# A change to a kernel

A Trainium2 kernel in Tile. Each change is traced through the code before it is run; then its result is given, and at the end why.

## The inputs

From the reference program:

~~~python
D_MODEL = 2048
BATCH = 1
SEQ = 256
DEPTH = 1
SGU_GROUPS = 8
SGU_WIDTH = 1024
SGU_GROUP_DIM = SGU_WIDTH // SGU_GROUPS
CHUNK = 128
DIFF_HEADS = 8
DIFF_HEAD_DIM = 64
DIFF_V_DIM = 2 * DIFF_HEAD_DIM
DIFF_QK_WIDTH = DIFF_HEADS * 2 * DIFF_HEAD_DIM
DIFF_WIDTH = DIFF_HEADS * DIFF_V_DIM
Q_BLOCK = 128
N_BRANCHES = 2
IN_COLS = 2 * SGU_WIDTH + 2 * DIFF_QK_WIDTH + DIFF_WIDTH + N_BRANCHES * D_MODEL
N_GROUPS = 4
EXPERTS_PER_GROUP = 4
N_EXPERTS = N_GROUPS * EXPERTS_PER_GROUP
EXPERT_FF = 512
TOP_K_IN_GROUP = 2
RMS_EPS = 1e-6
LN_EPS = 1e-5
kernel_name = "hybrid_sgu_diffattn_hmoe_encoder"
_drawn_inputs = setup_inputs
def setup_inputs(seed: int = 0) -> dict:
    key = jax.random.key(seed)
    ks = jax.random.split(key, 24)
    f32 = jnp.float32
    def nrm(k, shape, scale):
        return jax.random.normal(k, shape, f32) * scale
    L, D = DEPTH, D_MODEL
    return {
        "x": nrm(ks[0], (BATCH, SEQ, D), 1.0),
        "norm1_g": 1.0 + nrm(ks[1], (L, D), 0.02),
        "w_in": nrm(ks[2], (L, D, IN_COLS), D ** -0.5),
        "b_gate": nrm(ks[3], (L, N_BRANCHES, D), 0.02),
        "sgu_ln_g": 1.0 + nrm(ks[4], (L, SGU_WIDTH), 0.02),
        "sgu_ln_b": nrm(ks[5], (L, SGU_WIDTH), 0.02),
        "sgu_w": nrm(ks[6], (L, SGU_GROUPS, CHUNK, CHUNK), CHUNK ** -0.5),
        "sgu_b": 1.0 + nrm(ks[7], (L, SGU_GROUPS, CHUNK), 0.02),
        "lam_q1": nrm(ks[8], (L, DIFF_HEAD_DIM), 0.1),
        "lam_k1": nrm(ks[9], (L, DIFF_HEAD_DIM), 0.1),
        "lam_q2": nrm(ks[10], (L, DIFF_HEAD_DIM), 0.1),
        "lam_k2": nrm(ks[11], (L, DIFF_HEAD_DIM), 0.1),
        "diff_norm_g": 1.0 + nrm(ks[12], (L, DIFF_V_DIM), 0.02),
        "w_proj_a": nrm(ks[13], (L, SGU_WIDTH, D), SGU_WIDTH ** -0.5),
        "w_proj_b": nrm(ks[14], (L, DIFF_WIDTH, D), DIFF_WIDTH ** -0.5),
        "w_out": nrm(ks[15], (L, D, D), D ** -0.5),
        "norm2_g": 1.0 + nrm(ks[16], (L, D), 0.02),
        "router_g_w": nrm(ks[17], (L, D, N_GROUPS), D ** -0.5),
        "router_g_b": nrm(ks[18], (L, N_GROUPS), 0.01),
        "router_e_w": nrm(ks[19], (L, D, N_EXPERTS), D ** -0.5),
        "router_e_b": nrm(ks[20], (L, N_EXPERTS), 0.01),
        "w1": nrm(ks[21], (L, N_EXPERTS, D, EXPERT_FF), D ** -0.5),
        "w3": nrm(ks[22], (L, N_EXPERTS, D, EXPERT_FF), D ** -0.5),
        "w2": nrm(ks[23], (L, N_EXPERTS, EXPERT_FF, D), EXPERT_FF ** -0.5),
        "final_g": 1.0 + nrm(jax.random.fold_in(key, 99), (D,), 0.02),
    }
def setup_inputs(seed=0):
    import zlib
    import numpy as np
    out = dict(_drawn_inputs(seed))
    spreads = {}
    factors = {'b_gate': 5.726,
     'sgu_ln_g': 25.725,
     'sgu_ln_b': 25.371,
     'sgu_b': 23.414,
     'lam_k1': 12.298,
     'lam_q2': 4.567,
     'diff_norm_g': 24.237,
     'router_g_b': 23.279,
     'router_e_b': 42.534,
     'final_g': 8.104,
     'norm2_g': 8.0}
    for name, (base, spread) in spreads.items():
        noise = np.random.default_rng([zlib.crc32(name.encode()), seed]).standard_normal(out[name].shape)
        drawn = base * np.exp(spread * noise) if base else spread * noise
        out[name] = __import__('jax').numpy.asarray(drawn.astype(out[name].dtype))
    for name, factor in factors.items():
        out[name] = (out[name] * factor).astype(out[name].dtype)
    return out
~~~

## The kernel

This version passes the check below. Parts that the changes do not touch are left out, as marked.

~~~python
import math
from collections import deque
from contextlib import ExitStack
import concourse.bass as bass
import concourse.tile as tile
from concourse import mybir
from concourse._compat import with_exitstack
F32 = mybir.dt.float32
F32R = mybir.dt.float32r
BF16 = mybir.dt.bfloat16
I32 = mybir.dt.int32
AF = mybir.ActivationFunctionType
OP = mybir.AluOpType
AX = mybir.AxisListType.X
D = 2048
S = 256
NK = D // 128
HEADS = 8
NG = 4
NE = 16
CAP = 64
LAM_INIT = 0.8 - 0.6
N_SLOTS = 27
N_RING = 3
class Slots:
    def __init__(self, pool, n):
        self.pool, self.idle, self.count = pool, deque(range(n)), 0
    def take(self, dtype=F32, oldest=False):
        i = self.idle.popleft() if oldest else self.idle.pop()
        self.count += 1
        t = self.pool.tile([128, 2048], dtype, name=f"slot{i}_{self.count}", tag=f"slot{i}")
        return t, i
    def give(self, *slots):
        for s in slots:
            self.idle.append(s[1])
class Stream:
    def __init__(self, nc, slots, blocks):
        self.nc, self.slots = nc, slots
        self.blocks = iter(blocks)
        self.ring = [slots.take(F32R) for _ in range(N_RING)]
        self.turn = 0
    def whole(self):
        s = self.slots.take(oldest=True)
        self.nc.sync.dma_start(s[0], next(self.blocks))
        self.slots.give(s)
        return s[0]
    def parts(self, ahead=None, fine=False):
        nc = self.nc
        s = self.slots.take(oldest=True)
        block = next(self.blocks)
        if ahead is None:
            nc.sync.dma_start(s[0], block)
        self.slots.give(s)
        out = []
        for k in (0, 2):
            both = self.ring[self.turn % N_RING][0]
            self.turn += 1
            hi, lo = both[:, :1024], both[:, 1024:]
            if ahead is not None:
                ahead(k)
            step = 512 if fine else 1024
            for d in range(0, 1024, step):
                w, h, l = s[0][:, k * 512 + d:k * 512 + d + step], hi[:, d:d + step], lo[:, d:d + step]
                if ahead is not None:
                    nc.sync.dma_start(w, block[:, k * 512 + d:k * 512 + d + step])
                nc.scalar.copy(h, w)
                nc.vector.tensor_tensor(l, w, h.bitcast(F32), op=OP.subtract)
            out += [(k + i, hi[:, i * 512:i * 512 + 512], lo[:, i * 512:i * 512 + 512]) for i in range(2)]
        return out
    def done_with_parts(self):
        self.slots.give(*self.ring[1:])
        return self.ring[0]
@with_exitstack
def encoder(ctx, tc, A, out, stop=None):
    nc = tc.nc
    V, SC, PE, GP = nc.vector, nc.scalar, nc.tensor, nc.gpsimd
    consts = ctx.enter_context(tc.tile_pool(name="consts", bufs=1))
    slot_pool = ctx.enter_context(tc.tile_pool(name="slots", bufs=1))
    work = ctx.enter_context(tc.tile_pool(name="work", bufs=2))
    tiny = ctx.enter_context(tc.tile_pool(name="tiny", bufs=4))
    dram = ctx.enter_context(tc.tile_pool(name="dram", bufs=1, space=bass.MemoryType.DRAM))
    psum = ctx.enter_context(tc.tile_pool(name="psum", bufs=2, space=bass.MemoryType.PSUM))
    slots = Slots(slot_pool, N_SLOTS)
    def acc(name="acc"):
        return psum.tile([128, 1024], F32, name=name, tag="acc", bufs=2)
    def bank(name="bank"):
        return psum.tile([128, 512], F32, name=name, tag="bank", bufs=4)
    def wk(dtype=F32, name="wk"):
        return work.tile([128, 512], dtype, name=name, tag="wk")
    def small(shape, name, dtype=F32, bufs=2):
        return tiny.tile(shape, dtype, name=name, bufs=bufs)
    def rows(ap, n, parts=128):
        return bass.AP(tensor=ap.tensor, offset=ap.offset, ap=[[0, parts], [1, n]])
    def rsqrt(dst, src):
        GP.tensor_tensor(dst, src, mhalf[:, 0:1].to_broadcast(list(src.shape)), op=OP.pow)
    def split(hi, lo, src):
        SC.copy(hi, src)
        V.tensor_tensor(lo, src, hi.bitcast(F32), op=OP.subtract)
    w_in, pa, pb, w_out, w13, w2 = (A[n] for n in ("w_in", "w_proj_a", "w_proj_b", "w_out", "w13", "w2"))
    blocks = []
    def flat(ap):
        names = "abcd"[:len(ap.shape) - 1]
        return ap.rearrange(f"p {' '.join(names)} -> p ({' '.join(names)})")
    def add(ap):
        blocks.extend(flat(ap[i]) for i in range(ap.shape[0]))
# ... lines 106 to 113 left out
    OUT_ORDER = (0, 0), (0, 1), (1, 0), (1, 1), (0, 2), (0, 3), (1, 2), (1, 3)
# ... lines 115 to 123 left out
    stream = Stream(nc, slots, blocks)
    early = slots.take()
    early_used = [0]
    def part(buffer, shape, at):
        n = math.prod(shape)
        v = buffer[:, at[0]:at[0] + n]
        at[0] += n
        names = "abcd"[:len(shape)]
        return v if len(shape) == 1 else v.rearrange(f"p ({' '.join(names)}) -> p {' '.join(names)}",
                                                     **dict(zip(names, shape)))
    def early_tile(shape):
        return part(early[0], shape, early_used)
    dead, dead_used = early_tile((1280,)), [0]
    def dead_tile(shape):
        return part(dead, shape, dead_used)
    dist = dead_tile((2, S))
# ... lines 140 to 143 left out
    g2 = consts.tile([128, NK], F32, name="g2")
    hTh = [slots.take(F32R), slots.take(F32R)]
    hTl = [slots.take(F32R), slots.take(F32R)]
    mhalf = consts.tile([128, 1], F32, name="mhalf")
    GP.memset(mhalf, -0.5)
    eps = consts.tile([128, 1], F32, name="eps")
    V.memset(eps, 1e-6)
    most = consts.tile([128, 1], I32, name="most")
    SC.activation(most.bitcast(F32), eps, AF.Square)
    ones_r = consts.tile([128, 128], F32R, name="ones")
    ones = ones_r.bitcast(F32)
    ident = consts.tile([128, 128], F32, name="ident")
    jp = wk(name="jp")[:, :128]
    GP.iota(jp, pattern=[[1, 128]], base=0, channel_multiplier=-1, allow_small_or_imprecise_dtypes=True)
    V.tensor_scalar(ones_r, jp, 0.0, 1.0, op0=OP.mult, op1=OP.add)
    V.tensor_scalar(ident, jp, 0.0, None, op0=OP.is_equal)
    before, all1 = (early_tile((64,)).bitcast(BF16) for _ in range(2))
    V.tensor_scalar(before, jp, 0.0, None, op0=OP.is_gt)
    V.memset(all1, 1.0)
    quarters = early_tile((32,))
# ... lines 164 to 171 left out
    rcol = consts.tile([128, 2], F32, name="rcol")
    def x_in(c):
        half = xT[c // 4][0][:, c % 4 * 512:c % 4 * 512 + 512]
        nc.sync.dma_start(half, A["xT"].rearrange("p k t -> p (k t)")[:, c * 512:(c + 1) * 512])
        for k in range(2 * c, 2 * c + 2):
            i, kk = divmod(k, 8)
            SC.activation(hh[i][:, kk], xv[i][:, kk], AF.Copy, scale=g1[:, k:k + 1])
            V.scalar_tensor_tensor(hl[i][:, kk], xv[i][:, kk], g1[:, k:k + 1], hh[i][:, kk].bitcast(F32),
                                   op0=OP.mult, op1=OP.subtract)
    def x_norm():
        total = xT[0][0][:, :512]
        for c in range(8):
            sq = xT[c // 4][0][:, c % 4 * 512:c % 4 * 512 + 512]
            SC.activation(sq, sq, AF.Square)
            if c:
                V.tensor_tensor(total, total, sq, op=OP.add)
        ssq = bank("ssq")
        PE.matmul(ssq, ones, total, start=True, stop=True)
        slots.give(*xT)
        SC.copy(rb, ssq[:, :S])
        V.tensor_tensor(rb, rb, ssq[:, S:], op=OP.add)
        SC.activation(rb, rb, AF.Sqrt, scale=1.0 / D, bias=eps)
        V.reciprocal(rb, rb)
        rp = bank("rp")
        for t in range(2):
            PE.matmul(rp[:, t:t + 1], rb[0:1, t * 128:(t + 1) * 128], ones[0:1, 0:1], start=t == 0, stop=t == 1,
                      skip_group_check=True)
        V.tensor_copy(rcol, rp[:, :2])
    def cols_group(xh, xl, nk, n_blocks, first_of_all=False):
        ps = acc()
        for b in range(n_blocks):
            for k, wh, wl in stream.parts((lambda k: x_in(2 * b + k // 2)) if first_of_all else None, first_of_all and b == 0):
                kk = b * 4 + k
                a, al = xh[kk // 8][:, kk % 8], xl[kk // 8][:, kk % 8]
                for w, v, first in ((wh, a, True), (wh, al, False), (wl, a, False)):
                    for j in range(4):
                        PE.matmul(ps[:, j * S:(j + 1) * S], w[:, j * 128:(j + 1) * 128], v,
                                  start=kk == 0 and first and j % 2 == 0,
                                  stop=kk == nk - 1 and w is wl and j % 2 == 1, skip_group_check=True)
        if first_of_all:
            x_norm()
        return ps.rearrange("p (j t) -> p j t", j=4)
    def toks_block(ps, xh, xl, b, nb):
        for k, wh, wl in stream.parts():
            kk = b * 4 + k
            a, al = xh[kk // 8][:, kk % 8], xl[kk // 8][:, kk % 8]
            steps = [(v, w, t) for v, w in ((a, wh), (a, wl), (al, wh)) for t in range(2)]
            if kk == nb * 4 - 1:
                steps.sort(key=lambda s: s[2])
            for v, w, t in steps:
                PE.matmul(ps[:, t * 512:(t + 1) * 512], v[:, t * 128:(t + 1) * 128], w,
                          start=kk == 0 and v is a and w is wh, stop=kk == nb * 4 - 1 and v is al)
    rb4 = rb[:, None, :].to_broadcast([128, 4, S])
    def z_cols(first_of_all=False):
        return cols_group(hh, hl, NK, 4, first_of_all)
    def toks_group(xh, xl, nb):
        ps = acc()
        for b in range(nb):
            toks_block(ps, xh, xl, b, nb)
        return ps.rearrange("p (t n) -> p t n", t=2)
    def z_toks():
        return toks_group(hh, hl, 4)
    view = lambda s, k: s[0].rearrange("p (k n) -> p k n", k=k)
    half = slice(0, 64), slice(64, 128)
    heads = slots.take()
    oT = view(heads, 8)
# ... lines 238 to 243 left out
    def evac_q(i):
        c = slice(4 * i, 4 * i + 4)
        q = oT[:, c]
        V.tensor_tensor(q, z_cols(i == 0), rb4, op=OP.mult)
        for m in range(2):
            a, b = half[m], half[1 - m]
            SC.copy(q2[m][a, c], q[a])
            V.tensor_tensor(q2[m][b, c], q[a], q2[m][a, c].bitcast(F32), op=OP.subtract)
    def evac_k(i):
        c = slice(4 * i, 4 * i + 4)
        k = oT[:, c]
        V.tensor_tensor(k, z_cols(), rb4, op=OP.mult)
        for m in range(2):
            a, b = half[m], half[1 - m]
            SC.copy(k2[m][a, c], k[a])
            SC.copy(k2[m][b, c], k[a])
            V.tensor_tensor(kl[m][a, c], k[a], k2[m][a, c].bitcast(F32), op=OP.subtract)
    def evac_vb(i):
        ps = z_toks()
        for t in range(2):
            c = slice(i * 512, (i + 1) * 512)
            SC.activation(vh[:, t, c], ps[:, t], AF.Copy, scale=rcol[:, t:t + 1])
            V.scalar_tensor_tensor(vl[:, t, c], ps[:, t], rcol[:, t:t + 1], vh[:, t, c].bitcast(F32),
                                   op0=OP.mult, op1=OP.subtract)
# ... lines 268 to 295 left out
        wh, wl = (wk(F32R, name=n).rearrange("p (k q) -> p k q", k=2) for n in ("wh", "wl"))
        split(wh, wl, wT)
        ps = bank("oT")[:, :S]
# ... lines 299 to 304 left out
    def head_norm(h):
        o = oT[:, h:h + 2]
        sq, sh, sl = bank("osq"), wk(F32R, name="osh"), wk(F32R, name="osl")
# ... lines 308 to 310 left out
        PE.matmul(ms, ones_r, sh, start=True, stop=False)
        PE.matmul(ms, ones_r, sl, start=False, stop=True)
        r = wk(name="or")
        SC.activation(r, ms, AF.Sqrt, scale=1.0 / 128, bias=eps)
        V.reciprocal(r, r)
        V.scalar_tensor_tensor(o, o, dg8, r.rearrange("p (h q) -> p h q", h=2), op0=OP.mult, op1=OP.mult)
        split(bh[:, h:h + 2], bl[:, h:h + 2], o)
    def gelu_v(i):
        ps = z_toks()
        for t in range(2):
            SC.activation(vg[:, t, i * 512:(i + 1) * 512], ps[:, t], AF.Gelu_apprx_tanh, scale=rcol[:, t:t + 1])
            V.bn_stats(vst[:, t, i], vg[:, t, i * 512:(i + 1) * 512])
    def gelu_u(i):
        V.tensor_tensor(uT[:, 4 * i:4 * i + 4], z_cols(), rb4, op=OP.mult)
        SC.activation(uT[:, 4 * i:4 * i + 4], uT[:, 4 * i:4 * i + 4], AF.Gelu_apprx_tanh)
    def layer_norm():
        for t in range(2):
            mv = small([128, 2], "mv")
            V.bn_aggr(mv, vst[:, t])
            r = small([128, 1], "lnr")
            V.tensor_scalar(r, mv[:, 1:2], 1e-5, None, op0=OP.add)
            rsqrt(r, r)
            V.tensor_scalar(vg[:, t], vg[:, t], mv[:, 0:1], r, op0=OP.subtract, op1=OP.mult)
            V.tensor_tensor(vg[:, t], vg[:, t], lnp[:, 0], op=OP.mult)
            V.tensor_tensor(vg[:, t], vg[:, t], lnp[:, 1], op=OP.add)
    def spatial(g):
        ps = bank("mixed").rearrange("p (g n t) -> p g n t", g=2, n=2)
        for j in range(2):
            for n in range(2):
                PE.matmul(ps[:, j, n], vg[:, n, (g + j) * 128:(g + j + 1) * 128], sw[:, g + j],
                          start=j == 0 and n == 0, stop=j == 1 and n == 1, skip_group_check=True)
        m = wk(name="m").rearrange("p (g n t) -> p g n t", g=2, n=2)
        V.tensor_tensor(m, ps, sb[:, g:g + 2, None, :].to_broadcast([128, 2, 2, 128]), op=OP.add)
        m2 = m.rearrange("p g n t -> p g (n t)")
        V.tensor_tensor(m2, m2, uT[:, g:g + 2], op=OP.mult)
        split(ah[:, g:g + 2], al[:, g:g + 2], m2)
    evac_q(0)
    SC.copy(g2, columns[:, NK:2 * NK])
    rw = early_tile((NK, 32))
    nc.sync.dma_start(rw, A["router_w"])
    V.tensor_tensor(rw, rw, g2[:, :, None].to_broadcast([128, NK, 32]), op=OP.mult)
    rbias = early_tile((NG + NE,))
    nc.sync.dma_start(rbias, rows(A["router_b"], NG + NE))
    iota1 = consts.tile([128, CAP], F32, name="iota1")
    GP.iota(iota1, pattern=[[1, CAP]], base=1, channel_multiplier=0, allow_small_or_imprecise_dtypes=True)
    earlier = early_tile((4, 4))
    V.memset(earlier, 0.0)
    for i in range(1, 4):
        V.memset(earlier[:, i, :i], 1.0)
    V.scalar_tensor_tensor(dist, dist, -1.0, dist, op0=OP.mult, op1=OP.max)
    bias_rows = dram.tile([2 * NK, 128], F32, name="bias_rows")
    bt, br = bank("bt")[:2 * NK, :128], wk(name="br")[:2 * NK, :128]
    PE.transpose(bt, bg, ident)
    V.tensor_copy(br, bt)
    nc.sync.dma_start(bias_rows, br)
    dg8 = consts.tile([128, 1], F32, name="dg8")
    V.tensor_scalar(dg8, dg, 1.0 - LAM_INIT, None, op0=OP.mult)
    lv = dead_tile((4, 64))
    nc.sync.dma_start(lv, rows(A["lam"], 256).rearrange("p (i n) -> p i n", i=4))
    nlam = consts.tile([128, 1], F32, name="nlam")
    ld = consts.tile([128, 2], F32, name="ld")
    lsc = dead_tile((64,))
    for i in range(2):
        V.scalar_tensor_tensor(lsc, lv[:, 2 * i], 1.0, lv[:, 2 * i + 1], op0=OP.mult, op1=OP.mult,
                               accum_out=ld[:, i:i + 1])
    SC.activation(ld, ld, AF.Exp)
    V.tensor_scalar(nlam, ld[:, 0:1], ld[:, 1:2], LAM_INIT, op0=OP.subtract, op1=OP.add)
    V.tensor_scalar(nlam, nlam, -1.0, None, op0=OP.mult)
    evac_k(0)
# ... lines 380 to 392 left out
    lnp = view(lns, 2)
    nc.sync.dma_start(lnp[:, 0], rows(A["sgu_ln_g"], 1024))
    nc.sync.dma_start(lnp[:, 1], rows(A["sgu_ln_b"], 1024))
    sw = sgs[0][:, :1024].rearrange("p (g t) -> p g t", g=8)
    sb = sgs[0][:, 1024:].rearrange("p (g t) -> p g t", g=8)
    nc.sync.dma_start(sw, A["sgu_w"])
    nc.sync.dma_start(sb, rows(A["sgu_b"], 1024).rearrange("p (g t) -> p g t", g=8))
    gelu_v(0)
    head(3)
# ... lines 402 to 412 left out
    ah, al = view(ahs, 8), view(als, 8)
    gates = [[], []]
    def gate(i, b):
        ps = z_toks()
        g = view(gates[b][i // 2], 4)[:, i % 2 * 2:i % 2 * 2 + 2]
        for t in range(2):
            V.scalar_tensor_tensor(g[:, t], ps[:, t], rcol[:, t:t + 1], view(bgs, 4)[:, i % 2 * 2 + b], op0=OP.mult, op1=OP.add)
        SC.activation(g, g, AF.Sigmoid)
    for i in range(4):
        if i % 2 == 0:
            if i:
                slots.give(bgs)
            for b in range(2):
                gates[b].append(slots.take())
            bgs = slots.take()
            for j in range(4):
                c = j % 2 * NK + (i + j // 2) * 4
                nc.sync.dma_start(view(bgs, 4)[:, j], rows(bias_rows[c:c + 4], 512))
        for b in range(2):
            gate(i, b)
# ... lines 433 to 441 left out
    mhs, mls = [slots.take(F32R) for _ in range(2)], [slots.take(F32R) for _ in range(2)]
    mh, ml = [view(s, 8) for s in mhs], [view(s, 8) for s in mls]
    for n in range(4):
        ga, gb = (view(gates[b][n // 2], 4)[:, n % 2 * 2:n % 2 * 2 + 2] for b in range(2))
        V.tensor_tensor(ga, toks_group([ah], [al], 2), ga, op=OP.mult)
        V.tensor_tensor(gb, toks_group([bh], [bl], 2), gb, op=OP.mult)
        for t in range(2):
            V.tensor_tensor(ga[:, t], ga[:, t], gb[:, t], op=OP.add)
        for h in range(2):
            tp = bank("mT").rearrange("p (j t) -> p j t", j=2)
            for j in range(2):
                for t in range(2):
                    c = (2 * h + j) * 128
                    PE.transpose(tp[:, j, t * 128:(t + 1) * 128], ga[:, t, c:c + 128], ident)
            r = slice(n % 2 * 4 + 2 * h, n % 2 * 4 + 2 * h + 2)
            split(mh[n // 2][:, r], ml[n // 2][:, r], tp)
        if n % 2 == 1:
            slots.give(gates[0][n // 2], gates[1][n // 2])
    slots.give(ahs, als, bhs, bls)
    x1 = [slots.take()[0].rearrange("p (t n) -> p t n", t=2) for _ in range(2)]
    for c in range(2):
        for t in range(2):
            nc.sync.dma_start(x1[c][:, t], A["x"][t, :, c * 1024:(c + 1) * 1024])
    def x1_cols(t, n):
        return x1[n // 2][:, t, n % 2 * 512:n % 2 * 512 + 512]
    lgT = bank("logitsT")
    ss = consts.tile([128, 2, 4], F32, name="ss")
    def add_x(n, ps):
        for t in range(2):
            x = x1_cols(t, n)
            V.tensor_tensor(x, ps[:, t * 512:(t + 1) * 512], x, op=OP.add)
            tp = bank("tp")
            for j in range(4):
                PE.transpose(tp[:, j * 128:(j + 1) * 128], x[:, j * 128:(j + 1) * 128], ident)
            xT1 = wk(name="xT1")
            V.tensor_copy(xT1, tp)
            for j in range(4):
                PE.matmul(lgT[j * 32:(j + 1) * 32, t * 128:(t + 1) * 128], rw[:, n * 4 + j],
                          xT1[:, j * 128:(j + 1) * 128], start=n == 0 and t == 0, stop=n == 3 and t == 1,
                          skip_group_check=True, tile_position=(0, j * 32))
            SC.activation(bank("sq"), x, AF.Square, accum_out=ss[:, t, n:n + 1])
    for n in (0, 2):
        ps = acc(), acc()
        for i, b in OUT_ORDER:
            toks_block(ps[i], mh, ml, b, 4)
            if b == 3:
                add_x(n + i, ps[i])
            if n == 2 and i and b % 2:
                slots.give(mhs[b // 2], mls[b // 2])
    rows_split = stream.done_with_parts()
    r2 = consts.tile([128, 2], F32, name="r2")
    V.tensor_reduce(r2, ss, axis=AX, op=OP.add)
    V.tensor_scalar(r2, r2, 1.0 / D, 1e-6, op0=OP.mult, op1=OP.add)
    rsqrt(r2, r2)
    routing = wk(name="routing")
    routing_used = [0]
    def routed(shape):
        return part(routing, shape, routing_used)
    L = routed((2, NG + NE))
    lgs = wk(name="lgs")
    lg = bank("logits")
    for t in range(2):
        c = slice(t * 128, (t + 1) * 128)
        V.tensor_copy(lgs[:, c], lgT[:, c])
        last = PE.matmul(lg[:, t * 20:(t + 1) * 20], lgs[:, c], quarters[:, :20], start=t == 0, stop=t == 1,
                         skip_group_check=True)
    idle = bank("idle")
    def spin(last, n):
        with tc.issue_after(last.ins):
            for _ in range(n):
                last = PE.matmul(idle[:, :128], ident, x1[0][:, 0, :128], start=True, stop=True)
        return last
    spin(last, 11)
    for t in range(2):
        V.scalar_tensor_tensor(L[:, t], lg[:, t * 20:(t + 1) * 20], r2[:, t:t + 1], rbias, op0=OP.mult, op1=OP.add)
    NF = NG + 1
    L4 = L.rearrange("p t (f i) -> p (t f) i", i=4)
    beat = routed((2, NF, 4))
    b4 = beat.rearrange("p t f i -> p (t f) i")
    li, lj = L4[:, :, :, None].to_broadcast([128, 2 * NF, 4, 4]), L4[:, :, None, :].to_broadcast([128, 2 * NF, 4, 4])
    more, same = routed((2 * NF, 4, 4)), routed((2 * NF, 4, 4))
    V.tensor_tensor(more, lj, li, op=OP.is_gt)
    V.tensor_tensor(same, lj, li, op=OP.is_equal)
    V.tensor_tensor(same, same, earlier[:, None, :, :].to_broadcast([128, 2 * NF, 4, 4]), op=OP.mult)
    V.tensor_tensor(more, more, same, op=OP.add)
    V.tensor_reduce(b4, more, axis=AX, op=OP.add)
    goh = routed((2, NG))
    V.tensor_scalar(goh, beat[:, :, 0], 0.0, None, op0=OP.is_equal)
    gohb = goh[:, :, :, None].to_broadcast([128, 2, NG, 4])
    sel = consts.tile([128, 2, NG, 4], BF16, name="sel")
    V.scalar_tensor_tensor(sel, beat[:, :, 1:], 1.5, gohb, op0=OP.is_lt, op1=OP.mult)
    sel = sel.rearrange("p t g e -> p t (g e)")
    rk = bank("rank")
    for i, (o, m, t) in enumerate(((0, before, 0), (16, before, 1), (16, all1, 0), (32, all1, 0), (32, all1, 1))):
        last = PE.matmul(rk[:, o:o + 16], m, sel[:, t], start=i == 0, stop=i == 4, skip_group_check=True)
    spin(last, 4)
    place = consts.tile([128, 2, NE], F32, name="place")
    V.scalar_tensor_tensor(place, rk[:, :32].rearrange("p (t e) -> p t e", t=2), 1.0, sel, op0=OP.add, op1=OP.mult)
    def one_hots(d, q):
        V.tensor_tensor(d, iota1[:, None, None, :].to_broadcast([128, 2, 4, CAP]),
                        place[:, :, 4 * q:4 * q + 4, None].to_broadcast([128, 2, 4, CAP]), op=OP.is_equal)
    cw3 = consts.tile([128, 2, NE // 2, 3], F32, name="cw3")
    def weigh():
        ex, mx4, z4 = routed((2, NF, 4)), routed((2 * NF,)), routed((2, NF))
        e4 = ex.rearrange("p t f i -> p (t f) i")
        V.tensor_reduce(mx4, L4, axis=AX, op=OP.max)
        V.tensor_tensor(e4, L4, mx4[:, :, None].to_broadcast([128, 2 * NF, 4]), op=OP.subtract)
        SC.activation(e4, e4, AF.Exp)
        gw = routed((2, NG))
        V.tensor_reduce(z4[:, :, 0], ex[:, :, 0], axis=AX, op=OP.add)
        V.tensor_tensor(gw, ex[:, :, 0], goh, op=OP.mult)
        V.scalar_tensor_tensor(ex[:, :, 1:], beat[:, :, 1:], 1.5, ex[:, :, 1:], op0=OP.is_lt, op1=OP.mult)
        V.tensor_reduce(z4[:, :, 1:], ex[:, :, 1:], axis=AX, op=OP.add)
        V.reciprocal(z4, z4)
        V.tensor_tensor(gw, gw, z4[:, :, 1:], op=OP.mult)
        V.tensor_tensor(gw, gw, z4[:, :, 0, None].to_broadcast([128, 2, NG]), op=OP.mult)
        V.tensor_copy(cw3[:, :, :, 2], r2[:, :, None].to_broadcast([128, 2, NE // 2]))
        for t in range(2):
            V.tensor_tensor(cw3[:, t, :, :2].rearrange("p (g i) j -> p g i j", g=NG),
                            ex[:, t, 1:].rearrange("p g (i j) -> p g i j", i=2),
                            gw[:, t, :, None, None].to_broadcast([128, NG, 2, 2]), op=OP.mult)
    split_v = [rows_split[0][:, i * 512:(i + 1) * 512].rearrange("p (t i n) -> p t i n", t=2, i=2) for i in range(3)]
    xg_v = [dead[:, i * 512:(i + 1) * 512].rearrange("p (k s) -> p k s", k=2) for i in range(2)]
    slot_c = consts.tile([128, NE // 2], F32, name="slot_c")
    slot_r = consts.tile([128, NE], F32, name="slot_r")
    def gather():
        for q in range(NE // 4):
            d = rows_split[0][:, 1536:].rearrange("p (t j s) -> p t j s", t=2, j=4)
            one_hots(d, q)
            dt = d.rearrange("p t j s -> p t (j s)")
            for b in range(8):
                ps, xg = bank("gather"), xg_v[b % 2]
                for k in range(2):
                    kk = b * 2 + k
                    s, x = split_v[kk % 3], x1[kk // 8][:, :, kk % 8 * 128:kk % 8 * 128 + 128]
                    SC.copy(s[:, :, 0], x)
                    V.tensor_tensor(s[:, :, 1], x, s[:, :, 0].bitcast(F32), op=OP.subtract)
                    for t in range(2):
                        for i in range(2):
                            mm = PE.matmul(ps[:, k * S:(k + 1) * S], s[:, t, i], dt[:, t], start=k == t == i == 0,
                                           stop=k == t == i == 1, skip_group_check=True)
                if q == b == 0:
                    mm = spin(mm, 2)
                g = g2[:, b * 2:b * 2 + 2]
                SC.activation(xg[:, 0], ps[:, :S], AF.Copy, scale=g[:, 0:1])
                out = V.tensor_scalar(xg[:, 1], ps[:, S:], g[:, 1:2], None, op0=OP.mult)
                if b == 6:
                    scatter(q, d)
                yield xg, mm.ins, out.ins
    def scatter(q, d):
        if q == 0:
            PTs.append(slots.take(F32R))
        PT, pt, c = view(PTs[0], 8), bank("pt"), bank("c")
        for p in range(2):
            for t in range(2):
                dp = d[:, t, 2 * p:2 * p + 2].bitcast(F32).rearrange("p j s -> p (j s)")
                PE.transpose(pt[:, p * S + t * 128:p * S + (t + 1) * 128], dp, ident)
                PE.matmul(c[:, 3 * p:3 * p + 3], dp, cw3[:, t, 2 * q + p], start=t == p == 0, stop=t == p == 1,
                          skip_group_check=True)
        SC.copy(PT[:, 2 * q:2 * q + 2], pt.rearrange("p (i t) -> p i t", i=2))
        for j in range(2):
            h = slice(j * CAP, j * CAP + CAP)
            cj = c[h, :6].rearrange("p (i j) -> p i j", j=3)
            V.tensor_copy(slot_c[h, 2 * q:2 * q + 2], cj[:, :, j])
            for i in range(2):
                r = slot_r[i * CAP:i * CAP + CAP, 4 * q:4 * q + 4].rearrange("p (i j) -> p i j", j=2)
                V.tensor_copy(r[:, :, j], cj[:, :, 2])
    def swiglu(q, s13):
        out = []
        for p in range(2):
            g = wk(name="g")
            for j in range(2):
                h, ps = slice(j * CAP, (j + 1) * CAP), s13[p][:, j * 512:(j + 1) * 512]
                r = slot_r[:, 4 * q + 2 * p + j:4 * q + 2 * p + j + 1]
                silu = SC.activation(g[h], ps[:CAP], AF.Silu, scale=r[:CAP])
                done = V.scalar_tensor_tensor(g[h], ps[CAP:], r[CAP:], g[h], op0=OP.mult, op1=OP.mult)
            out.append(g)
        if q == 0:
            with tc.issue_after(silu.ins):
                nc.scalar.dma_start(g_rows, A["final_g"].rearrange("(n c) -> n c", n=4))
        if q == 1:
            with tc.issue_after(done.ins):
                V.tensor_copy(beyond, most)
        return out
    def turn(q, gated):
        if q % 2 == 0:
            hids.append(slots.take())
        for p in range(2):
            f = bank("f")
            for j in range(4):
                PE.transpose(f[:, j * 128:(j + 1) * 128], gated[p][:, j * 128:(j + 1) * 128], ident)
            SC.copy(view(hids[-1], 4)[:, 2 * (q % 2) + p], f)
    beyond = consts.tile([128, 1], I32, name="beyond")
    hids, PTs = [], []
    gathering = gather()
    xg, last, scaled = next(gathering)
    gf, g_rows = [], rw.rearrange("p k e -> p (k e)")[0:4, :]
    def final_rows():
        gf.append(slots.take()[0])
        for n in range(4):
            c, ps = slice(n * 512, (n + 1) * 512), bank("gf")
            mm = PE.matmul(ps, ident[0:4, n:n + 1].to_broadcast([4, 128]), g_rows, start=True, stop=True)
            SC.copy(gf[0][:, c], ps)
        return mm.ins
    with tc.issue_after(scaled):
        V.tensor_reduce(most, rk[:, 32:48], axis=AX, op=OP.max)
        weigh()
    gated = None
    for q in range(NE // 4):
        s13 = acc("s13"), acc("s13")
        for b in range(8):
            for j in range(4):
                if j == (2 if q == b == 0 else 0):
                    with tc.issue_after(last):
                        if q == 3 and b == 5:
                            last = final_rows()
                        if b == 1 and gated:
                            turn(q - 1, gated)
                        xg_next, last, _ = next(gathering, (None, last, None))
                with tc.issue_after(last):
                    w = stream.whole().rearrange("p (i k n) -> p i k n", i=2, k=2)
                    ps = s13[j // 2][:, j % 2 * 512:j % 2 * 512 + 512]
                    for k in range(2):
                        for i in range(2):
                            mm = PE.matmul(ps[i * CAP:(i + 1) * CAP], xg[:, k, j * CAP:(j + 1) * CAP], w[:, i, k],
                                           start=b == k == 0, stop=b == 7 and k == 1)
                last = mm.ins
            xg = xg_next
        gated = swiglu(q, s13)
    slots.give(early, rows_split)
    PT = view(PTs[0], 8)
    xf, zf, gf = [slots.take()[0] for _ in range(2)], [slots.take()[0] for _ in range(2)], gf[0]
    most_v = nc.values_load_multi_w_load_instructions(beyond[0:1, 0:1], min_val=0, max_val=S, bass_reorder=False)[1][0]
    sf = consts.tile([128, 2, 4], F32, name="sf")
    rf = consts.tile([128, 2], F32, name="rf")
    def last_norm(n, t, x):
        V.tensor_tensor(zf[t][:, n * 512:(n + 1) * 512], x, gf[:, n * 512:(n + 1) * 512], op=OP.mult)
    def last_scale():
        V.tensor_reduce(rf, sf, axis=AX, op=OP.add)
        V.tensor_scalar(rf, rf, 1.0 / D, 1e-6, op0=OP.mult, op1=OP.add)
        rsqrt(rf, rf)
    def back(n, p, ya, ys):
        c = slice(n * 512, (n + 1) * 512)
        if p == 0 and n == 3:
            for t in range(2):
                PE.matmul(ya[:, t], ident, x1_cols(t, n), start=True, stop=False)
        for i, (y, cy) in enumerate(ys):
            for t in range(2):
                PE.matmul(ya[:, t, cy], PT[:, p, t * 128:(t + 1) * 128], y,
# ... lines 691 to 699 left out
    waiting = None
# ... lines 701 to 736 left out
        idle = [s[0] for s in (slots.take() for _ in range(len(slots.idle)))]
# ... lines 738 to 749 left out
        turn, eid, mask, ce = (hidT[:, 1536 + 32 * i:1536 + 32 * i + n] for i, n in enumerate((1, NE, NE, 2)))
# ... lines 751 to 847 left out
def kernel(**inputs):
# ... lines 849 to 852 left out
    for name, a in layout(inputs).items():
        arrays[f"in_{name}_dram"] = a
        aps[name] = nc.dram_tensor(f"in_{name}_dram", a.shape, mybir.dt.from_np(a.dtype), kind="ExternalInput").ap()
    out = nc.dram_tensor("out_0_dram", (1, S, D), F32, kind="ExternalOutput").ap()
# ... lines 857 to 861 left out
~~~

## The check

Each version is built for the chip and then run in the instruction-level simulator with its race detector on. The run must end, and the outputs must be finite and agree with the reference within bounds. A version can fail by a data race, a semaphore race, a deadlock, NaN or inf, wrong values, a read of memory that it has not written, or a refusal by the build. The simulator fills memory that was never written with NaN and refuses most reads of bytes that still belong to an earlier tile. Tile gives a tile its slot at its first write; tiles of one tag take their slots in the order in which the code first writes them, while other ready work may be reordered; a deadlock over slots is found when the kernel is built.

## Change 1, to the kernel above

~~~diff
--- before.py
+++ after.py
@@ -1,6 +1,6 @@
 import math
 from collections import deque
-from contextlib import ExitStack
+from contextlib import ExitStack, nullcontext
 import concourse.bass as bass
 import concourse.tile as tile
 from concourse import mybir
@@ -211,6 +211,25 @@
         if first_of_all:
             x_norm()
         return ps.rearrange("p (j t) -> p j t", j=4)
+    def toks_last(ps, xh, xl, b, add, turn, logits):
+        parts = stream.parts()
+        for t in range(2):
+            for k, wh, wl in parts:
+                kk = b * 4 + k
+                a, al = xh[kk // 8][:, kk % 8], xl[kk // 8][:, kk % 8]
+                with tc.issue_after(mm.ins) if t == 1 and k == 2 else nullcontext():
+                    for v, w in (a, wh), (a, wl), (al, wh):
+                        mm = PE.matmul(ps[:, t * 512:(t + 1) * 512], v[:, t * 128:(t + 1) * 128], w, start=False,
+                                       stop=k == 3 and v is al)
+                if t == 1 and k == 1:
+                    with tc.issue_after(mm.ins):
+                        x_first, mm = turn(0)
+            add(t)
+        with tc.issue_after(mm.ins):
+            mm = logits(0, x_first)
+        with tc.issue_after(mm.ins):
+            x_second, mm = turn(1)
+        return mm, lambda: logits(1, x_second)
     def toks_block(ps, xh, xl, b, nb):
         for k, wh, wl in stream.parts():
             kk = b * 4 + k
@@ -353,10 +372,10 @@
     nc.sync.dma_start(rbias, rows(A["router_b"], NG + NE))
     iota1 = consts.tile([128, CAP], F32, name="iota1")
     GP.iota(iota1, pattern=[[1, CAP]], base=1, channel_multiplier=0, allow_small_or_imprecise_dtypes=True)
-    earlier = early_tile((4, 4))
-    V.memset(earlier, 0.0)
-    for i in range(1, 4):
-        V.memset(earlier[:, i, :i], 1.0)
+    later = early_tile((4, 4))
+    V.memset(later, 0.0)
+    for i in range(3):
+        V.memset(later[:, i, i + 1:], 1.0)
     V.scalar_tensor_tensor(dist, dist, -1.0, dist, op0=OP.mult, op1=OP.max)
     bias_rows = dram.tile([2 * NK, 128], F32, name="bias_rows")
     bt, br = bank("bt")[:2 * NK, :128], wk(name="br")[:2 * NK, :128]
@@ -464,90 +483,118 @@
             nc.sync.dma_start(x1[c][:, t], A["x"][t, :, c * 1024:(c + 1) * 1024])
     def x1_cols(t, n):
         return x1[n // 2][:, t, n % 2 * 512:n % 2 * 512 + 512]
-    lgT = bank("logitsT")
+    lgT = [bank("logitsT") for _ in range(2)]
     ss = consts.tile([128, 2, 4], F32, name="ss")
-    def add_x(n, ps):
-        for t in range(2):
-            x = x1_cols(t, n)
-            V.tensor_tensor(x, ps[:, t * 512:(t + 1) * 512], x, op=OP.add)
-            tp = bank("tp")
-            for j in range(4):
-                PE.transpose(tp[:, j * 128:(j + 1) * 128], x[:, j * 128:(j + 1) * 128], ident)
-            xT1 = wk(name="xT1")
-            V.tensor_copy(xT1, tp)
-            for j in range(4):
-                PE.matmul(lgT[j * 32:(j + 1) * 32, t * 128:(t + 1) * 128], rw[:, n * 4 + j],
-                          xT1[:, j * 128:(j + 1) * 128], start=n == 0 and t == 0, stop=n == 3 and t == 1,
-                          skip_group_check=True, tile_position=(0, j * 32))
-            SC.activation(bank("sq"), x, AF.Square, accum_out=ss[:, t, n:n + 1])
+    def add_x(n, t, ps):
+        x = x1_cols(t, n)
+        V.tensor_tensor(x, ps[:, t * 512:(t + 1) * 512], x, op=OP.add)
+        SC.activation(dead[:, :512], x, AF.Square, accum_out=ss[:, t, n:n + 1])
+    def turn_x(n, t):
+        tp = bank("tp")
+        for j in range(4):
+            mm = PE.transpose(tp[:, j * 128:(j + 1) * 128], x1_cols(t, n)[:, j * 128:(j + 1) * 128], ident)
+        xT1 = wk(name="xT1")
+        V.tensor_copy(xT1, tp)
+        return xT1, mm
+    def logits(n, t, xT1):
+        for j in range(4):
+            mm = PE.matmul(lgT[t][j * 32:(j + 1) * 32, :128], rw[:, n * 4 + j], xT1[:, j * 128:(j + 1) * 128],
+                           start=n == 0, stop=n == 3, skip_group_check=True, tile_position=(0, j * 32))
+        return mm
     for n in (0, 2):
         ps = acc(), acc()
         for i, b in OUT_ORDER:
-            toks_block(ps[i], mh, ml, b, 4)
-            if b == 3:
-                add_x(n + i, ps[i])
+            if (n, i, b) == (2, 1, 3):
+                last, logits_last = toks_last(ps[i], mh, ml, b, lambda t: add_x(3, t, ps[1]), lambda t: turn_x(3, t),
+                                              lambda t, x: logits(3, t, x))
+            else:
+                toks_block(ps[i], mh, ml, b, 4)
+                if b == 3:
+                    for t in range(2):
+                        add_x(n + i, t, ps[i])
+                        logits(n + i, t, turn_x(n + i, t)[0])
             if n == 2 and i and b % 2:
                 slots.give(mhs[b // 2], mls[b // 2])
     rows_split = stream.done_with_parts()
     r2 = consts.tile([128, 2], F32, name="r2")
-    V.tensor_reduce(r2, ss, axis=AX, op=OP.add)
-    V.tensor_scalar(r2, r2, 1.0 / D, 1e-6, op0=OP.mult, op1=OP.add)
-    rsqrt(r2, r2)
     routing = wk(name="routing")
     routing_used = [0]
     def routed(shape):
         return part(routing, shape, routing_used)
-    L = routed((2, NG + NE))
+    NF = NG + 1
+    L = routed((2, NF * 4))
+    pairs, more = routed((2, NF, 4, 4)), routed((2, NF, 4, 5))
+    for i in range(4):
+        V.memset(more[:, :, :, i, 4], 3.0 - i)
     lgs = wk(name="lgs")
-    lg = bank("logits")
-    for t in range(2):
-        c = slice(t * 128, (t + 1) * 128)
-        V.tensor_copy(lgs[:, c], lgT[:, c])
-        last = PE.matmul(lg[:, t * 20:(t + 1) * 20], lgs[:, c], quarters[:, :20], start=t == 0, stop=t == 1,
-                         skip_group_check=True)
     idle = bank("idle")
     def spin(last, n):
-        with tc.issue_after(last.ins):
+        with tc.issue_after(last):
             for _ in range(n):
-                last = PE.matmul(idle[:, :128], ident, x1[0][:, 0, :128], start=True, stop=True)
+                last = PE.matmul(idle[:, :128], ident, x1[0][:, 0, :128], start=True, stop=True).ins
         return last
-    spin(last, 11)
-    for t in range(2):
-        V.scalar_tensor_tensor(L[:, t], lg[:, t * 20:(t + 1) * 20], r2[:, t:t + 1], rbias, op0=OP.mult, op1=OP.add)
-    NF = NG + 1
-    L4 = L.rearrange("p t (f i) -> p (t f) i", i=4)
-    beat = routed((2, NF, 4))
-    b4 = beat.rearrange("p t f i -> p (t f) i")
-    li, lj = L4[:, :, :, None].to_broadcast([128, 2 * NF, 4, 4]), L4[:, :, None, :].to_broadcast([128, 2 * NF, 4, 4])
-    more, same = routed((2 * NF, 4, 4)), routed((2 * NF, 4, 4))
-    V.tensor_tensor(more, lj, li, op=OP.is_gt)
-    V.tensor_tensor(same, lj, li, op=OP.is_equal)
-    V.tensor_tensor(same, same, earlier[:, None, :, :].to_broadcast([128, 2 * NF, 4, 4]), op=OP.mult)
-    V.tensor_tensor(more, more, same, op=OP.add)
-    V.tensor_reduce(b4, more, axis=AX, op=OP.add)
-    goh = routed((2, NG))
-    V.tensor_scalar(goh, beat[:, :, 0], 0.0, None, op0=OP.is_equal)
-    gohb = goh[:, :, :, None].to_broadcast([128, 2, NG, 4])
-    sel = consts.tile([128, 2, NG, 4], BF16, name="sel")
-    V.scalar_tensor_tensor(sel, beat[:, :, 1:], 1.5, gohb, op0=OP.is_lt, op1=OP.mult)
-    sel = sel.rearrange("p t g e -> p t (g e)")
-    rk = bank("rank")
-    for i, (o, m, t) in enumerate(((0, before, 0), (16, before, 1), (16, all1, 0), (32, all1, 0), (32, all1, 1))):
-        last = PE.matmul(rk[:, o:o + 16], m, sel[:, t], start=i == 0, stop=i == 4, skip_group_check=True)
-    spin(last, 4)
+    lg = []
+    def scaled_logits(t):
+        r = r2[:, t:t + 1]
+        V.tensor_reduce(r, ss[:, t], axis=AX, op=OP.add)
+        V.tensor_scalar(r, r, 1.0 / D, 1e-6, op0=OP.mult, op1=OP.add)
+        rsqrt(r, r)
+        c = slice(t * 128, (t + 1) * 128)
+        (V.tensor_copy if t else SC.copy)(lgs[:, c], lgT[t][:, :128])
+        lg = bank("logits")
+        mm = PE.matmul(lg[:, :20], lgs[:, c], quarters[:, :20], start=True, stop=True)
+        V.scalar_tensor_tensor(L[:, t], lg[:, :20], r, rbias, op0=OP.mult, op1=OP.add)
+        return mm.ins
+    L4 = L.rearrange("p t (f i) -> p t f i", i=4)
+    beat, goh = routed((2, NF, 4)), routed((2, NG))
+    sel4 = consts.tile([128, 2, NG, 4], BF16, name="sel")
+    sel = sel4.rearrange("p t g e -> p t (g e)")
     place = consts.tile([128, 2, NE], F32, name="place")
-    V.scalar_tensor_tensor(place, rk[:, :32].rearrange("p (t e) -> p t e", t=2), 1.0, sel, op0=OP.add, op1=OP.mult)
-    def one_hots(d, q):
-        V.tensor_tensor(d, iota1[:, None, None, :].to_broadcast([128, 2, 4, CAP]),
-                        place[:, :, 4 * q:4 * q + 4, None].to_broadcast([128, 2, 4, CAP]), op=OP.is_equal)
+    def select(t):
+        l, pr, mr = L4[:, t], pairs[:, t], more[:, t]
+        V.tensor_tensor(pr, l[:, :, :, None].to_broadcast([128, NF, 4, 4]), l[:, :, None, :].to_broadcast([128, NF, 4, 4]),
+                        op=OP.is_ge)
+        V.tensor_tensor(pr, pr, later[:, None, :, :].to_broadcast([128, NF, 4, 4]), op=OP.mult)
+        V.tensor_tensor(mr[:, :, :, :4], pr.rearrange("p f i j -> p f j i"), pr, op=OP.subtract)
+        V.tensor_reduce(beat[:, t], mr, axis=AX, op=OP.add)
+        V.tensor_scalar(goh[:, t], beat[:, t, 0], 0.0, None, op0=OP.is_equal)
+        return V.scalar_tensor_tensor(sel4[:, t], beat[:, t, 1:], 1.5, goh[:, t, :, None].to_broadcast([128, NG, 4]),
+                                      op0=OP.is_lt, op1=OP.mult)
+    def places(t, ranks):
+        V.scalar_tensor_tensor(place[:, t], ranks, 1.0, sel[:, t], op0=OP.add, op1=OP.mult)
+    def rank(ps, o, m, t, start, stop):
+        return PE.matmul(ps[:, o:o + NE], m, sel[:, t], start=start, stop=stop, skip_group_check=True)
+    with tc.issue_after(last.ins):
+        last = scaled_logits(0)
+    with tc.issue_after(last):
+        last = logits_last().ins
+    with tc.issue_after(last):
+        last = scaled_logits(1)
+    select(0)
+    with tc.issue_after(last):
+        rk0, rk = bank("rank"), bank("rank")
+        rank(rk0, 0, before, 0, True, True)
+        rank(rk, 0, all1, 0, True, False)
+        last = rank(rk, 16, all1, 0, False, False).ins
+    last = spin(last, 7)
+    places(0, rk0[:, :NE])
+    select(1)
+    with tc.issue_after(last):
+        rank(rk, 0, before, 1, False, False)
+        last = rank(rk, 16, all1, 1, False, True).ins
+    def one_hots(d, q, t):
+        V.tensor_tensor(d[:, t], iota1[:, None, :].to_broadcast([128, 4, CAP]),
+                        place[:, t, 4 * q:4 * q + 4, None].to_broadcast([128, 4, CAP]), op=OP.is_equal)
     cw3 = consts.tile([128, 2, NE // 2, 3], F32, name="cw3")
     def weigh():
-        ex, mx4, z4 = routed((2, NF, 4)), routed((2 * NF,)), routed((2, NF))
+        used = [40]
+        ex, mx4, z4 = (part(routing, s, used) for s in ((2, NF, 4), (2 * NF,), (2, NF)))
+        l4 = L.rearrange("p t (f i) -> p (t f) i", i=4)
         e4 = ex.rearrange("p t f i -> p (t f) i")
-        V.tensor_reduce(mx4, L4, axis=AX, op=OP.max)
-        V.tensor_tensor(e4, L4, mx4[:, :, None].to_broadcast([128, 2 * NF, 4]), op=OP.subtract)
+        V.tensor_reduce(mx4, l4, axis=AX, op=OP.max)
+        V.tensor_tensor(e4, l4, mx4[:, :, None].to_broadcast([128, 2 * NF, 4]), op=OP.subtract)
         SC.activation(e4, e4, AF.Exp)
-        gw = routed((2, NG))
+        gw = part(routing, (2, NG), used)
         V.tensor_reduce(z4[:, :, 0], ex[:, :, 0], axis=AX, op=OP.add)
         V.tensor_tensor(gw, ex[:, :, 0], goh, op=OP.mult)
         V.scalar_tensor_tensor(ex[:, :, 1:], beat[:, :, 1:], 1.5, ex[:, :, 1:], op0=OP.is_lt, op1=OP.mult)
@@ -567,27 +614,45 @@
     def gather():
         for q in range(NE // 4):
             d = rows_split[0][:, 1536:].rearrange("p (t j s) -> p t j s", t=2, j=4)
-            one_hots(d, q)
             dt = d.rearrange("p t j s -> p t (j s)")
             for b in range(8):
-                ps, xg = bank("gather"), xg_v[b % 2]
-                for k in range(2):
-                    kk = b * 2 + k
+                xg, rows = xg_v[b % 2], []
+                for kk in (2 * b, 2 * b + 1):
                     s, x = split_v[kk % 3], x1[kk // 8][:, :, kk % 8 * 128:kk % 8 * 128 + 128]
                     SC.copy(s[:, :, 0], x)
                     V.tensor_tensor(s[:, :, 1], x, s[:, :, 0].bitcast(F32), op=OP.subtract)
+                    rows.append(s)
+                g = g2[:, b * 2:b * 2 + 2]
+                def take_rows(k, ps, t, start, stop):
+                    for i in range(2):
+                        mm = PE.matmul(ps, rows[k][:, t, i], dt[:, t], start=start and i == 0, stop=stop and i == 1,
+                                       skip_group_check=True)
+                    return mm.ins
+                if q == b == 0:
+                    ps = [bank("gather")[:, :S] for _ in range(2)]
+                    last = ranked
                     for t in range(2):
-                        for i in range(2):
-                            mm = PE.matmul(ps[:, k * S:(k + 1) * S], s[:, t, i], dt[:, t], start=k == t == i == 0,
-                                           stop=k == t == i == 1, skip_group_check=True)
-                if q == b == 0:
-                    mm = spin(mm, 2)
-                g = g2[:, b * 2:b * 2 + 2]
-                SC.activation(xg[:, 0], ps[:, :S], AF.Copy, scale=g[:, 0:1])
-                out = V.tensor_scalar(xg[:, 1], ps[:, S:], g[:, 1:2], None, op0=OP.mult)
+                        if t:
+                            last = spin(last, 1)
+                            places(1, rk[:, :NE])
+                        one_hots(d, q, t)
+                        with tc.issue_after(last):
+                            for k in range(2):
+                                last = take_rows(k, ps[k], t, t == 0, t == 1)
+                else:
+                    both = bank("gather")
+                    ps = [both[:, :S], both[:, S:]]
+                    if b == 0:
+                        for t in range(2):
+                            one_hots(d, q, t)
+                    for k in range(2):
+                        for t in range(2):
+                            last = take_rows(k, ps[k], t, k == t == 0, k == t == 1)
+                SC.activation(xg[:, 0], ps[0], AF.Copy, scale=g[:, 0:1])
+                out = V.tensor_scalar(xg[:, 1], ps[1], g[:, 1:2], None, op0=OP.mult)
                 if b == 6:
                     scatter(q, d)
-                yield xg, mm.ins, out.ins
+                yield xg, last, out.ins
     def scatter(q, d):
         if q == 0:
             PTs.append(slots.take(F32R))
@@ -633,6 +698,7 @@
             SC.copy(view(hids[-1], 4)[:, 2 * (q % 2) + p], f)
     beyond = consts.tile([128, 1], I32, name="beyond")
     hids, PTs = [], []
+    ranked = last
     gathering = gather()
     xg, last, scaled = next(gathering)
     gf, g_rows = [], rw.rearrange("p k e -> p (k e)")[0:4, :]
@@ -644,7 +710,7 @@
             SC.copy(gf[0][:, c], ps)
         return mm.ins
     with tc.issue_after(scaled):
-        V.tensor_reduce(most, rk[:, 32:48], axis=AX, op=OP.max)
+        V.tensor_reduce(most, rk[:, 16:32], axis=AX, op=OP.max)
         weigh()
     gated = None
     for q in range(NE // 4):
~~~

### Trace

1. The diff, hunk by hunk.
- Import: adds `nullcontext`.
- `toks_last`: last output block split by t; PSUM acc halves; calls `turn`, `add`, `logits`; returns a deferred `logits(1, x_second)`.
- `earlier` becomes `later`, a (4, 4) mask in `early`.
- `lgT` becomes two tiles of tag "bank"; `add_x` split into `add_x`, `turn_x`, `logits`; the square goes to `dead[:, :512]`.
- Routing: `routing` and `lgs` (tag "wk"), `pairs`, `more`, `scaled_logits`, `select`, `places`, `rank`; tiles `rk0`, `rk`, `idle`, two `lg`.
- `weigh`: scratch restarts at column 40.
- `gather`: first block uses two banks, split by t.
- `ranked = last`; `most` reads `rk[:, 16:32]`.

2. `toks_last`. `stream.parts()` yields k = 0, 1, 2, 3. At t=0 each k issues three matmuls into `ps[:, 0:512]`; the group was opened with start at b=0, so `start=False` adds. At t=1, after k=1, `turn(0)` transposes `x1_cols(3, 0)`, which `add(0)` wrote after the t=0 trip. `stop` falls on k=3 with `al`. `mm` is bound before the first `issue_after(mm.ins)`. VectorE reads columns 0:512 of the acc tile while TensorE writes 512:1024: at 2 KiB per bank these are different banks. The arithmetic closes.

3. `lgT[t][j*32:(j+1)*32, :128]` with `start=n == 0`. Does one start clear another group's bits? The Trainium skill's PSUM page gives the zero region as the bank times the written quadrants; each j writes its own quadrant, and each t its own bank. The blocks come in order n = 0, 1, 2, 3, so `stop=n == 3` is last. Closed.

4. Ranking sum. `pr[i,j]` = (l_i >= l_j) for j > i, else 0. `mr[j,i] = pr[i,j] - pr[j,i]`, and column 4 holds 3 - j. The sum for j is the count of i<j with l_i >= l_j, minus the count of i>j with l_j >= l_i, plus 3 - j, which is the count of i>j with l_i > l_j. That equals the old `beat`. For j=0 the constant is 3, for j=3 it is 0. Values agree, ties included.

5. Columns of `routing`: L 40, pairs 160 (to 200), more 200 (to 400), beat 40 (to 440), goh 8 (to 448), under 512. `weigh` uses 40+40+10+10+8 = 108, inside the spent `pairs` region. No live value is overwritten.

6. Rank PSUM. `rk` starts with `all1` × sel0 at 0:16, which clears the bank's bits; 16:32 with `start=False` then overwrites. Later, `before` × sel1 adds at 0:16 and `all1` × sel1 adds at 16:32. So 0:16 is the rank offset for t=1 and 16:32 the totals that `most` reads. `rk0` holds t=0. Correct.

7. Tag "bank", 4 buffers. During the projection two `lgT` tiles are held and two serve `tp`. At the first gather `rk`, `idle` and two gather tiles are live; `rk0` is released by `places(0, ...)`, which `one_hots(d, 0, 0)` needs anyway. Before that, `lgT[0]` and the first `lg` are released by reads that wait for nothing later. No cycle over banks.

8. Tag "wk". `wk` asks `work.tile([128, 512], dtype, name=name, tag="wk")` from a pool with `bufs=2`. First writes in code order from the end of `toks_last`: `x_first` (V copy in `turn(0)`), `x_second` (in `turn(1)`), `routing` (`V.memset(more[:, :, :, i, 4], 3.0 - i)`), `lgs` (`SC.copy` in `scaled_logits(0)`). With slots A and B: `x_first` in A, `x_second` in B. `logits(0, x_first)` reads A, after which A goes to `routing`. `routing` stays live through `select` and `weigh`. `lgs` therefore needs B.

9. When is B released? The only reader of `x_second` is `lambda: logits(1, x_second)`, called at `with tc.issue_after(last): last = logits_last().ins`. Here `last` is what `scaled_logits(0)` returned: the matmul `PE.matmul(lg[:, :20], lgs[:, c], quarters[:, :20], ...)`. `issue_after` adds an edge from each traced TensorE instruction to it, so all four logits matmuls must follow that matmul.

10. Can anything break the loop? That matmul reads `lgs[:, 0:128]`, so it follows the `SC.copy`, which is the first write of `lgs` and waits for a slot. The slot waits for the release of `x_second`, which waits for the logits matmuls, which wait for the matmul on `lgs`. Could A be the free one instead? `routing` is first written before `lgs` in code order, and its later users `select(0)` and `L[:, t]` sit behind that same `lgs` matmul, so `routing` cannot be released either. Could the scheduler run `logits_last` earlier? The explicit edge forbids that. Could `x_second` be dead already? Its four reads are traced after `scaled_logits(0)`. The cycle closes.

11. A check of the count against the old code: there `xT1` was fully read before `lgs` was written, which leaves only `lgs` and `routing`, at most two. `wh`/`wl` in `head` likewise are two. The new order needs three: `x_second`, `routing`, `lgs`.

12. Remaining places. `dead[:, :512]` as square output is SBUF written by ScalarE, and later `xg_v` writes are ordered as accesses of one tile; the lines that carve other pieces of `dead` are partly left out, and the verdict does not rest on them. In `gather`, the first block's two banks each start at t=0 and stop at t=1; the other blocks keep the shared bank with one start. `rows` is shadowed only inside `gather`.

13. Weighing: values, bits and banks hold. The demand for three "wk" tiles with two slots, pinned by `issue_after`, is certain on every schedule and appears while the kernel is built, before any run. The forecast is a deadlock over slots.

Verdict before the run: it deadlocks (chance of passing: 4 in 100).

### Result

The version deadlocked.

~~~text
DeadlockException: Deadlock detected!
Tile slot9_168_5053 (needed by I-5054, InstDMACopy from kernel.py::44) is waiting for a slot of tag 'slot9' of pool 'slots' (bufs=1); all of that tag's slots are held by slot9_144_4807.
Tile slot22_169_5074 (needed by I-5075, InstDMACopy from kernel.py::44) is waiting for a slot of tag 'slot22' of pool 'slots' (bufs=1); all of that tag's slots are held by slot22_145_4813.
Tile slot21_170_5080 (needed by I-5081, InstDMACopy from kernel.py::44) is waiting for a slot of tag 'slot21' of pool 'slots' (bufs=1); all of that tag's slots are held by slot21_146_4834.
Tile slot4_171_5086 (needed by I-5087, InstDMACopy from kernel.py::44) is waiting for a slot of tag 'slot4' of pool 'slots' (bufs=1); all of that tag's slots are held by slot4_147_4840.
Tile slot10_172_5092 (needed by I-5093, InstDMACopy from kernel.py::44) is waiting for a slot of tag 'slot10' of pool 'slots' (bufs=1); all of that tag's slots are held by slot10_148_4861.
Tile slot11_173_5115 (needed by I-5116, InstDMACopy from kernel.py::44) is waiting for a slot of tag 'slot11' of pool 'slots' (bufs=1); all of that tag's slots are held by slot11_149_4867.
Tile slot15_174_5121 (needed by I-5122, InstDMACopy from kernel.py::44) is waiting for a slot of tag 'slot15' of pool 'slots' (bufs=1); all of that tag's slots are held by slot15_150_4873.
Tile slot14_175_5127 (needed by I-5128, InstDMACopy from kernel.py::44) is waiting for a slot of tag 'slot14' of pool 'slots' (bufs=1); all of that tag's slots are held by slot14_151_4879.
Tile slot5_180_5185 (needed by I-5186, InstDMACopy from kernel.py::44) is waiting for a slot of tag
  line 923, in kernel: with tile.TileContext(nc, schedule_with_timeline_sim=True) as tc:
~~~

## Trying a fix

Steps 8 to 10 found it. The message's printed lines, cut before any "wk" line, show only later `whole()` loads held back, as slot9_168_5053 by slot9_144_4807. `lgs` needs another home; `dead[:, 1024:]` has its 256 columns, clear of `xg_v` and the square output.

~~~diff
--- before.py
+++ after.py
@@ -527,5 +527,5 @@
     for i in range(4):
         V.memset(more[:, :, :, i, 4], 3.0 - i)
-    lgs = wk(name="lgs")
+    lgs = dead[:, 1024:]
     idle = bank("idle")
     def spin(last, n):
~~~

Tag "wk" then holds at most `x_second` and `routing`, which fits its two buffers, and the copy into `lgs` waits for no slot. The `issue_after` order stays, and no SBUF is added. The 1280 columns of `dead` leave exactly 2 × 128. Pieces carved there on left-out lines are likely spent by now. The remaining risk is a second cycle over "bank" that the cut message hides, although step 7's count holds. Chance of passing: 86 in 100.

The patched version passed the check.

The run confirms that the slot cycle is gone and that no second cycle over "bank" was hidden; the patched version was not run on a chip. The patch cures the fault for the check: it keeps every `issue_after` edge and gives up no part of the change. The forecast guessed at left-out lines for the pieces of `dead`, and the run found no conflict there. No further place to mend shows in the printed lines.

## Why change 1 failed

The deciding rule is the stated rule of the check: a tile takes its slot at its first write, tiles of one tag in code order. A tile whose first write must come before the last read of an earlier one therefore needs a slot other than that earlier tile's.

Before the change, `add_x` traced its logits matmuls right after each copy into `xT1`, so no read of `xT1` waited for `lgs`.

On a chip. The build stops while the instructions are being ordered, so no program exists and nothing reaches a chip.

The trace in hindsight. The forecast was right, decided by steps 8 to 10. Step 2 is false: "`x1_cols(3, 0)`" should be `x1_cols(0, 3)`, since `turn_x(3, t)` calls `x1_cols(t, n)`. Step 7 is false: "`lgT[0]` and the first `lg` are released by reads that wait for nothing later". In the failing version the read of `lgT[0]` is the `SC.copy` into `lgs`, which waits for the four matmuls traced after it, and the read of `lg` follows it.

Recounted and holding: `routing` ends at column 448. The 108 of step 5 is the column at which the pieces of `weigh` end; they start at column 40 and take 68 columns. Step 11's word on `head` rests on partly left-out lines. The patched version keeps the ranking sums, the rank banks and the square into `dead`, and its pass settles the doubts on them for the check.

To carry over. When a change holds a consumer back with `tc.issue_after`, list the tiles of each tag that stay live until that consumer, in order of first write. Check that these, together with the most further tiles of the tag that must be live at one time on the way to the instruction it waits for, do not exceed the tag's `bufs`.
